# A change to a kernel

A Trainium2 kernel in raw Bass. Each change is traced through the code before it is run; then its result is given, and at the end why.

## The inputs

From the reference program:

~~~python
D_MODEL = 1024
BATCH = 1
SEQ = 256
DEPTH = 2
N_MEM = 256
EPS = 1e-6
A_WIDTH = 512
CONV_WIDTH = 3
POOL_WINDOWS = (2, 4, 8, 16)
POOL_GROUP = 128
B_WIDTH = 512
C_HEADS = 8
C_LATENT = 128
C_HEAD_DIM = 64
IDX_HEADS = 8
IDX_DIM = 64
DSA_TOPK_MAX = 256
Q_BLOCK = 128
REL_BUCKETS = 32
REL_MAX_DIST = 128
D_HEADS = 4
D_KEY = 128
D_VAL = 128
CHUNK = 64
X_HEADS = 4
X_HEAD_DIM = 256
N_KEYS = 128
N_EXPERTS = 16384
PEER_HEADS = 8
PEER_QDIM = 256
PEER_HALF = 128
PEER_TOPK = 16
PEER_BLOCK = 128
EVEN_SPLITS = (512, 512, 512, 512)
ODD_SPLITS = (1024, 128, 512, 64, 8, 512, 512, 512, 512)
EVEN_IN = 2048
ODD_IN = 3784
MIX_WIDTH = 1024
BLOCK = 128
MLA_HEADS = 8
MLA_Q_LORA = 256
MLA_KV_LORA = 128
MLA_NOPE = 64
MLA_ROPE = 32
MLA_V = 64
ROPE_BASE = 10000.0
DIL_HEADS = 8
DIL_HEAD_DIM = 64
DIL_PATTERNS = ((128, 1), (512, 4), (2048, 16))
SWA_Q_HEADS = 16
SWA_KV_HEADS = 2
SWA_HEAD_DIM = 64
SWA_WINDOW = 128
D_FF = -(-8 * D_MODEL // (3 * 256)) * 256
N_ODD = DEPTH // 2
def setup_inputs(seed=0):
    out = dict(first_inputs(seed))
    for name, value in second_inputs(seed + 1).items():
        if name != "x":
            out[name + "_2"] = value
    return out
def setup_inputs(seed=0):
    import zlib
    import numpy as np
    out = dict(_drawn_inputs(seed))
    spreads = {}
    factors = {'even_pool_scale': 2.901,
     'odd_kv_norm': 8.0,
     'odd_hg_norm': 6.684,
     'mem_norm': 5.988,
     'xattn_norm': 7.456,
     'peer_norm': 4.487,
     'e_q_norm_2': 7.498,
     'e_kv_norm_2': 4.002,
     'ffn_norm_2': 2.745,
     'o_sinks_2': 3.558}
    for name, (base, spread) in spreads.items():
        noise = np.random.default_rng([zlib.crc32(name.encode()), seed]).standard_normal(out[name].shape)
        drawn = base * np.exp(spread * noise) if base else spread * noise
        out[name] = __import__('jax').numpy.asarray(drawn.astype(out[name].dtype))
    for name, factor in factors.items():
        out[name] = (out[name] * factor).astype(out[name].dtype)
    return out
~~~

## The kernel

This version passes the check below. Parts that the changes do not touch are left out, as marked.

~~~python
from contextlib import ExitStack
import concourse.bass as bass
from concourse import mybir
import numpy as np
P = 128
T = 256
NT = T // P
D = 1024
DC = D // P
EPS = 1e-6
BLK = 1024
SLOTS = 2
NBUF = 4
BANKS = 4
ALL_BANKS = 8
FAR = -3.0e38
GONE = -3.3e38
NEG = -1.0e30
N_KEYS = 128
KTOP = 16
PH = 8
DSA_TOPK = 64
D_FF = 2816
FC = D_FF // P
LEVELS = (1, 2, 4, 8, 16, 32, 64, 128)
# ... lines 26 to 28 left out
ALU = mybir.AluOpType
ACT = mybir.ActivationFunctionType
AX = mybir.AxisListType
VECS = [("mix_norm", 16), ("xattn_norm", 16), ("peer_norm", 16), ("mem_norm", 8), ("final_norm", 8),
# ... lines 33 to 39 left out
NVEC = _n
CST = {"ident": 0, "ones": 128, "iota": 256}
NCST = 384
NORMS = [("mix0", DC, "mix_norm", 0), ("mem", DC, "mem_norm", 0), ("x0", DC, "xattn_norm", 0),
# ... lines 44 to 47 left out
NORM_NO = {n[0]: i for i, n in enumerate(NORMS)}
ADDS = {"mix0": "even_out", "x0": "x0o", "peer0": None, "mix1": "odd_out", "x1": "x1o", "peer1": None,
        "mix2": "e_out", "ffn0": "ffn0d", "mix3": "o_out", "ffn1": "ffn1d"}
def attention_items(kind):
    heads = {"x0": 4, "x1": 4, "dsa": 8, "mla": 16, "swa": 16}[kind]
    return [(h, tt) for h in range(heads) for tt in range(NT)]
ATT_LAG_PT, ATT_LAG_O = 2, 5
DEEP = 4
AHEAD = 40
POOLED = AHEAD + 3
def plan_groups():
    groups, blocks = [], []
    def g(key, reader):
        groups.append((key, reader))
    def lin(name, n, reader, per=1):
        for m in range(n):
            g((name, m), reader)
            for b in range(per):
                blocks.append(((name, m, b), (name, m)))
    def att(kind, reader):
        items = attention_items(kind)
        for i in range(len(items) + ATT_LAG_O):
            if i < len(items):
                g((kind, "S", i), reader)
            if 0 <= i - ATT_LAG_PT < len(items):
                g((kind, "PT", i - ATT_LAG_PT), "act")
            if 0 <= i - ATT_LAG_O < len(items):
                g((kind, "O", i - ATT_LAG_O), "dve")
        for tt in range(NT):
            for half in range(2):
                g((kind, "OT", tt, half), "both")
    def norm(name):
        g(("norm", name), "act")
    def keys_values(l):
        x = f"x{l}"
        lin(x + "k", 8, "act")
        if l == 0:
            norm(x)
        for hh in range(2):
            for tt in range(NT):
                g((x + "v", hh, tt), "act")
            for kp in range(4):
                blocks.append(((x + "v", hh, kp), (x + "v", hh, NT - 1)))
    def cross(l):
        x = f"x{l}"
        if l == 0:
            keys_values(0)
        else:
            norm(x)
        lin(x + "q", 8, "act")
        att(x, "act")
        lin(x + "o", 8, "dve")
# ... lines 100 to 190 left out
    def ffn(l):
        norm(f"ffn{l}")
        for m in range(FC):
            g((f"ffn{l}gu", m, 0), "act")
            g((f"ffn{l}gu", m, 1), "dve")
            for b in range(2):
                blocks.append(((f"ffn{l}gu", m, b), (f"ffn{l}gu", m, b)))
        lin(f"ffn{l}d", 8, "dve", per=3)
    ffn(0)
    norm("mix3")
    lin("swa_in", 9, "act")
    blocks.append((("sv",), ("sv", NT - 1)))
    for tt in range(NT):
        g(("sv", tt), "act")
# ... lines 205 to 211 left out
def build_stacks(nc, x, mem, vecs, cst, w_stream, iw_w, sinks, rel_bias, c_cnt, c_neg, c_masks, c_bucket,
                 c_rope, c_dil, c_swa, out):
    groups, blocks = plan_groups()
    NO = {key: n for n, (key, _) in enumerate(groups)}
    BNO = {key: n for n, (key, _) in enumerate(blocks)}
# ... lines 217 to 219 left out
    seen, rank = {"act": 0, "dve": 0}, []
# ... lines 221 to 223 left out
    bank_of, before, holder, turn = [], [], {}, 0
    for n, (key, _) in enumerate(groups):
# ... lines 226 to 232 left out
    with ExitStack() as ctx:
        def sb(name, shape, dt=F32):
            return ctx.enter_context(nc.sbuf_tensor(name, shape, dt))
        def sem(name):
            return ctx.enter_context(nc.semaphore(name))
        def stage(*wanted):
            with ExitStack() as scope:
                held = [scope.enter_context(nc.sbuf_tensor(name, [P] + list(shape), dt)) for name, shape, dt in wanted]
                return [t[tuple([slice(None)] * (len(w[1]) + 1))] for t, w in zip(held, wanted)]
        AR = 32768 - DC * T
# ... lines 243 to 303 left out
        root_sb = act_out[:, 0, :]
# ... lines 305 to 310 left out
        small = sb("small", [P, 96])
        eps = small[:, 80:81]
        lbv = sb("lbv", [P, 24])
        psum = [ctx.enter_context(nc.psum_tensor(f"bank{i}", [P, 512], F32)) for i in range(ALL_BANKS)]
        psacc = psum[BANKS:]
        relb_dram = nc.dram_tensor("relb_rows", [P, 8, 512], F32, kind="Internal").ap()
        h_dram = nc.dram_tensor("h_parked", [2, P, DC, T], F32, kind="Internal").ap()
        act_dram = nc.dram_tensor("act_parked", [N_KEYS, P, T], F32, kind="Internal").ap()
        x1k_dram = nc.dram_tensor("x1k_parked", [P, 8, T], F32, kind="Internal").ap()
        x1v_dram = nc.dram_tensor("x1v_parked", [P, 2, 1024], F32, kind="Internal").ap()
        FULL = slice(None)
        hn, memn, pr_q, wgt = (hnH, hnL), (memH, memL), (pr_qH, pr_qL), (wgtH, wgtL)
        ident, ones, iota = con[:, 0:128], con[:, 128:256], con[:, 256:384]
        def V(name, c):
            return vec[:, VOFF[name] + c:VOFF[name] + c + 1]
        def spread(ap, axis, n):
            u = ap.unsqueeze(axis)
            shape = list(u.shape)
            shape[axis] = n
            return u.broadcast_to(shape)
        group_done = sem("group_done")
        read_by = {"act": sem("read_by_act"), "dve": sem("read_by_dve")}
# ... lines 333 to 353 left out
        lb_max, lb_exp = sem("lb_max"), sem("lb_exp")
        hg_sig, hg_ln, hg_diff, hg_exp, hg_prod = [sem(n) for n in ("hg_sig", "hg_ln", "hg_diff", "hg_exp", "hg_prod")]
        ho_sq_s, silu_s, hg_y = sem("ho_squares"), sem("hg_silu"), sem("hg_y")
        ckv_sq_s, ckvn_s, rel_used = sem("ckv_sq"), sem("ckvn"), sem("rel_used")
        cq_sq_s, mla_n, mla_qk, ff_low = sem("cq_sq"), sem("mla_normed"), sem("mla_qk"), sem("ff_low")
        eps_set, sink_set = sem("eps_set"), sem("sink_set")
        out_done = sem("out_done")
        def freed_by(b):
            return blocks[b][1]
        def last_read(b):
            key = freed_by(b)
            if key[0] == "act":
                return len(groups)
            return NO[(f"peer{key[1]}slotT", NT - 1)] if key[0] == "peer" else NO[key]
        def split_high(eng, b, i=0):
            eng.wait_ge(slot_in[b // 2 % SLOTS], i * 16 + 16 * (b // 4 + 1))
            if b >= NBUF:
                key = freed_by(b - NBUF)
                if key[0] == "act":
                    eng.wait_ge(u_done, i * 4 + (key[1] * N_KEYS + key[2] + 1))
                elif key[0] == "peer":
                    eng.wait_ge(v_done, i * 4 + (key[1] * N_KEYS + key[2] + 1))
                else:
                    eng.wait_ge(group_done, NO[key] + 1)
            eng.activation(wH[:, b % NBUF, :], raw(b), ACT.Copy).then_inc(w_high, 1)
        pools = [range(BNO[(f"peer{l}q", 8, 0)], BNO[(f"peer{l}u", 0)] + POOLED) for l in range(2)]
        def split_low(eng, b, i=0):
            if isinstance(i, int) and any(b in (r.start, r.stop) for r in pools):
                eng.wait_ge(w_low, b)
            eng.wait_ge(w_high, i * 4 + (b + 1))
            eng.tensor_tensor(wL[:, b % NBUF, :], raw(b), wH[:, b % NBUF, :].bitcast(F32),
                              ALU.subtract).then_inc(w_low, 1)
        def raw(b):
            return ring[:, b // 2 % SLOTS, b % 2 * BLK:(b % 2 + 1) * BLK]
        fed = {}
        def feed(eng, n):
            if id(eng) not in fed:
                return
            nxt, split, own = fed[id(eng)]
            while nxt < len(blocks) and (nxt < NBUF or last_read(nxt - NBUF) < n):
                if own(nxt):
                    split(eng, nxt)
                nxt += 1
            fed[id(eng)][0] = nxt
        def read_of(eng, key):
            n = NO[key]
            feed(eng, n)
            eng.wait_ge(read_by[reader[n]], rank[n])
        def filled(eng, key):
            feed(eng, NO[key])
            eng.wait_ge(group_done, NO[key] + 1)
            return psum[bank_of[NO[key]]]
        att_base, probs_base, _b, _q = {}, {}, 0, 0
# ... lines 407 to 410 left out
        def att_span(kind, tt):
            return T if kind in ("x0", "x1") else (tt + 1) * P
        ATT_SCALE = {"x0": 256 ** -0.5, "x1": 256 ** -0.5, "dsa": 128 ** -0.5, "swa": 64 ** -0.5}
        def att_scale(kind, hd):
            if kind == "mla":
                return 96 ** -0.5 if hd < 8 else 64 ** -0.5
            return ATT_SCALE[kind]
        def att_bias(kind, hd, tt):
            if kind == "dsa":
                return od_relb[:, tt * 8 + hd, :]
            if kind == "mla":
                return ml_neg[:, tt, :] if hd < 8 else ml_dil[:, (hd - 8) * 2 + tt, :]
            return sw_bias[:, hd * 2 + tt, :]
        ATT_V = {"x0": 256, "x1": 256, "dsa": 128, "mla": 64, "swa": 64}
        def probs_done(eng, kind, j):
            if kind in ("x0", "x1"):
                read_of(eng, (kind, "S", j))
            else:
                feed(eng, NO[(kind, "S", j)])
                eng.wait_ge(att_probs, probs_base[kind] + j + 1)
        def added(eng, name, c=DC - 1):
            if name in ("peer0", "peer1"):
                read_of(eng, (name + "turned", c))
            else:
                read_of(eng, (ADDS[name], c))
# ... lines 436 to 520 left out
        def _(pe):
            at = [0]
            stands = [0]
            def bank(key):
                n = NO[key]
                assert n == at[0], (key, n, at[0])
                at[0] += 1
                reused(n)
                return psum[bank_of[n]]
            def reused(n):
                if before[n] is not None:
                    pe.wait_ge(read_by[reader[before[n]]], rank[before[n]])
            def w(key):
                b = BNO[key]
                if b >= stands[0]:
                    stands[0] = b + 1
                    pe.wait_ge(w_low, b + 1)
                return wH[:, b % NBUF, :], wL[:, b % NBUF, :]
            def product(dst, left, right, start, stop):
                (lh, ll), (rh, rl) = left, right
                pe.matmul(dst, lh, rh, start=start, stop=False, skip_group_check=True)
                pe.matmul(dst, lh, rl, start=False, stop=False, skip_group_check=True)
                return pe.matmul(dst, ll, rh, start=False, stop=stop, skip_group_check=True)
            def both(pair, *ix):
                return pair[0][ix], pair[1][ix]
            def norm(name, parts, ready, base):
                ps = bank(name)
                for c, part in enumerate(parts):
                    pe.wait_ge(ready, base + c + 1)
                    last = pe.matmul(ps[:, 0:T], ones, part, start=(c == 0), stop=(c == len(parts) - 1))
                last.then_inc(group_done, 1)
            def rms(name):
                i = NORM_NO[name]
                norm(("norm", name), [sq[:, c, :] for c in range(DC)], sq_done, DC * i)
            def normed(name, c):
                pe.wait_ge(hn_done, DC * NORM_NO[name] + c + 1)
            def lin(name, ms, src, nk=DC, per=1, width=P, rows=T, first=None):
                for m in ms:
                    ps = bank((name, m))
                    for k in range(nk):
                        blk = w((name, m, k // 8))
                        if first is not None and m == ms[0]:
                            first(k)
                        last = product(ps[0:width, 0:T], both(blk, FULL, slice(k % 8 * width, (k % 8 + 1) * width)),
                                       both(src, FULL, k), k == 0, k == nk - 1)
                    last.then_inc(group_done, 1)
            def token_major(keys, wkeys, src, cols=512):
                for tt, key in enumerate(keys):
                    ps = bank(key)
                    for k in range(DC):
                        per = DC // len(wkeys)
                        rhs = both(w(wkeys[k // per]), FULL, slice(k % per * cols, (k % per + 1) * cols))
                        last = product(ps[:, 0:cols], both(src, FULL, k, slice(tt * P, (tt + 1) * P)), rhs,
                                       k == 0, k == DC - 1)
                    last.then_inc(group_done, 1)
            def attention(kind, q_of, k_of, v_of):
                items = attention_items(kind)
                base = att_base[kind]
                hv = ATT_V[kind]
                for i in range(len(items) + ATT_LAG_O):
                    if i < len(items):
# ... lines 582 to 585 left out
                        for c in range(len(qs)):
                            last = pe.matmul(ps[:, 0:span], qs[c][:, tt * P:(tt + 1) * P], ks[c][:, 0:span],
                                             start=(c == 0), stop=(c == len(qs) - 1))
                        last.then_inc(group_done, 1)
                    j = i - ATT_LAG_PT
                    if 0 <= j < len(items):
# ... lines 592 to 594 left out
                        for s in range(att_span(kind, tt) // P):
                            last = pe.transpose(ps[:, s * P:(s + 1) * P], att_P[:, j % DEEP, s * P:(s + 1) * P], ident)
                        last.then_inc(group_done, 1)
                    j = i - ATT_LAG_O
                    if 0 <= j < len(items):
# ... lines 600 to 615 left out
            def keys_values(l):
                x = f"x{l}"
                lin(x + "k", range(8), memn)
                if l == 0:
                    rms(x)
                for hh in range(2):
                    token_major([(x + "v", hh, tt) for tt in range(NT)], [(x + "v", hh, kp) for kp in range(4)], memn)
# ... lines 623 to 638 left out
            def peer(l):
# ... lines 640 to 658 left out
                def evacuated(b):
                    pe.wait_ge(read_by[reader[held[b]]], rank[held[b]])
                def acts(i, c):
                    if isinstance(i, int) and 4 * i + c < BANKS:
                        evacuated(c)
                    else:
                        pe.wait_ge(u_read, i * 4 + (l * N_KEYS + c + 1 - BANKS))
                    pe.wait_ge(w_low, i * 4 + (b0 + c + 1))
                    blk = both((wH, wL), FULL, (b0 + c) % NBUF)
                    for k in range(DC):
                        last = product(psum[c % BANKS][:, 0:T], both(blk, FULL, slice(k * P, (k + 1) * P)),
                                       both(hn, FULL, k), k == 0, k == DC - 1)
                    last.then_inc(u_done, 1)
                def tokens(i, j):
                    if not isinstance(i, int):
                        pe.wait_ge(g_read, i * 4 + (l * T // 4 + j + 1 - BANKS))
                    elif j >= NT:
                        evacuated(BANKS + j)
                    pe.wait_ge(onehots, i * 4 + (l * T // 4 + j + 1))
                    for m in range(4):
                        k = (4 * j + m) % 8
                        last = pe.matmul(psacc[j][:, m * P:(m + 1) * P], onehot[:, k, :], onehot[:, 8 + k, :],
                                         start=True, stop=True)
                    last.then_inc(g_done, 1)
                def outs(i, c):
                    pe.wait_ge(wgt_low, i * 4 + (l * N_KEYS + c + 1))
                    pe.wait_ge(w_low, i * 4 + (b0 + N_KEYS + c + 1))
                    blk = both((wH, wL), FULL, (b0 + N_KEYS + c) % NBUF)
                    for tt in range(NT):
                        for half in range(2):
                            last = product(psacc[2 * tt + half][:, :],
                                           both(wgt, FULL, c % 2, slice(tt * P, (tt + 1) * P)),
                                           both(blk, FULL, slice(half * 512, (half + 1) * 512)),
                                           isinstance(i, int) and (i, c) == (0, 0), False)
                    last.then_inc(v_done, 1)
# ... lines 694 to 698 left out
                for tt in range(NT):
                    ps = bank((p + "slotT", tt))
                    pe.wait_ge(picks, NT * l + tt + 1)
                    for k, src in enumerate((pr_g[tt], pr_i1[tt], pr_i2[tt])):
                        last = pe.transpose(ps[:, k * P:(k + 1) * P], src.rearrange("p a b -> p (a b)"), ident)
                    last.then_inc(group_done, 1)
                for j in range(4):
                    acts(0, AHEAD + j)
# ... lines 707 to 721 left out
                for half in range(2):
                    for by in (act_sums, dve_sums):
                        pe.wait_ge(by, 2 * l + half + 1)
                    for c in range(4 * half, 4 * half + 4):
                        ps = bank((p + "turned", c))
                        for tt in range(NT):
                            last = pe.transpose(ps[:, tt * P:(tt + 1) * P], sums[:, tt, c * P:(c + 1) * P], ident)
                        last.then_inc(group_done, 1)
            def ffn(l):
                f = f"ffn{l}"
                rms(f)
                for m in range(FC):
                    for s in range(2):
                        ps = bank((f + "gu", m, s))
                        blk = w((f + "gu", m, s))
                        for k in range(DC):
                            if m == 0 and s == 0:
                                normed(f, k)
                            last = product(ps[:, 0:T], both(blk, FULL, slice(k * P, (k + 1) * P)), both(hn, FULL, k),
                                           k == 0, k == DC - 1)
                        last.then_inc(group_done, 1)
                pe.wait_ge(ff_low, FC * (l + 1))
                lin(f + "d", range(8), (ff_aH, ff_aL), nk=FC)
            pe.wait_ge(con_in, 32)
            rms("mix0")
            lin("even_in", range(8), hn, first=lambda k: normed("mix0", k))
            rms("mem")
            lin("even_in", range(8, 16), hn)
            for j in range(4):
                ps = bank(("pool", j))
                pe.wait_ge(pooled, j + 1)
                product(ps[:, 0:T], both(w(("pool",)), FULL, slice(j * P, (j + 1) * P)),
                        both((poolH, poolL), FULL, j), True, True).then_inc(group_done, 1)
            read_of(pe, ("pool", 3))
            pe.wait_ge(ev_y, 4)
# ... lines 757 to 765 left out
            for tt in range(NT):
                ps = bank(("iw", tt))
                for k in range(DC):
                    for part in hn:
                        last = pe.matmul(ps[:, 0:8], part[:, k, tt * P:(tt + 1) * P].bitcast(F32), iww[:, k, :],
                                         start=(k == 0 and part is hn[0]), stop=(k == DC - 1 and part is hn[1]))
                last.then_inc(group_done, 1)
            ps = bank(("ckvT",))
            pe.wait_ge(ckvn_s, 1)
# ... lines 775 to 801 left out
            for hd in range(4):
                last = pe.matmul(ps[:, hd * P:(hd + 1) * P], kl[:, hd * P:(hd + 1) * P], ql[:, hd * P:(hd + 1) * P],
                                 start=True, stop=True)
            last.then_inc(group_done, 1)
            read_of(pe, ("level256",))
            read_of(pe, ("level", LEVELS[-1], 1))
            read_of(pe, ("hi", 1))
            for hd in range(4):
# ... lines 810 to 813 left out
                pe.matmul(ps[:, P:T], od_hi[:, 1, c], hg_S[:, hd * 2 + 1, :], start=False,
                          stop=True).then_inc(group_done, 1)
            for hd in range(4):
                norm(("ho_sq", hd), [sq[:, hd, :]], ho_sq_s, hd)
# ... lines 818 to 820 left out
            for j in range(4):
                ps = bank(("yc", j))
                for e in range(2):
                    hd = 2 * j + e
                    last = product(ps[:, 0:T], both(w(("uv",)), FULL, slice(hd * P, (hd + 1) * P)),
                                   both((att_OTH, att_OTL), FULL, hd), e == 0, e == 1)
                last.then_inc(group_done, 1)
            read_of(pe, ("yc", 3))
            pe.wait_ge(hg_y, 4)
            lin("odd_out", range(8), (od_yH, od_yL))
            cross(1)
            peer(1)
            rms("final")
            rms("mix2")
            n96 = [3, 4]
            for m in range(13):
                lin("mla_in", [m], hn, width=96 if m in n96 else P,
                    first=(lambda k: normed("mix2", k)) if m == 0 else None)
                if m == 6:
                    norm(("cq_sq",), [sq[:, 0, :], sq[:, 1, :]], cq_sq_s, 0)
                if m == 8:
                    norm(("ckv2_sq",), [sq[:, 2, :]], cq_sq_s, 2)
            token_major([("vb", tt) for tt in range(NT)], [("vb", kp) for kp in range(4)], hn)
            pe.wait_ge(mla_n, 3)
            for b in range(4):
                for e in range(2):
                    for s in range(2):
                        ps = bank(("uq", 2 * b + e, s))
                        blk = w(("uq", b))
                        for k in range(2):
                            o = ((e * 2 + s) * 2 + k) * 96
                            last = product(ps[0:96, 0:T], both(blk, FULL, slice(o, o + 96)),
                                           both((ml_nH, ml_nL), FULL, k), k == 0, k == 1)
                        last.then_inc(group_done, 1)
            for hd in range(8):
                ps = bank(("uk", hd))
                product(ps[0:96, 0:T], both(w(("uk",)), FULL, slice(hd * 96, (hd + 1) * 96)),
                        both((ml_nH, ml_nL), FULL, 2), True, True).then_inc(group_done, 1)
            for tt in range(NT):
                ps = bank(("va", tt))
                product(ps[:, :], both((ml_nH, ml_nL), FULL, 2, slice(tt * P, (tt + 1) * P)),
                        both(w(("va",)), FULL, slice(0, 512)), True, True).then_inc(group_done, 1)
            read_of(pe, ("va", 1))
            pe.wait_ge(mla_qk, 8)
            def half_rows(buf, c, lo):
                return buf[64 * lo:64 * lo + 64, c, :]
# ... lines 867 to 885 left out
        def _(act):
            links, reads, splits = [0], [0], [0]
            fed[id(act)] = [0, split_high, lambda b: True]
            def link(ins):
                links[0] += 1
                ins.then_inc(chain_a, 1)
                act.wait_ge(chain_a, links[0])
            def take(key):
                assert reader[NO[key]] == "act" and rank[NO[key]] == reads[0] + 1, key
                reads[0] += 1
                return filled(act, key)
            def root(key, n):
                ps = take(key)
                act.activation(root_sb, ps[:, 0:T], ACT.Sqrt, bias=eps,
                               scale=1.0 / n).then_inc(read_by["act"], 1)
            def high(dst, src, key=None):
                if key:
                    read_of(act, key)
                else:
                    splits[0] += 1
                    act.wait_ge(values, splits[0])
                act.activation(dst, src, ACT.Copy).then_inc(highs, 1)
            def high_of(key, dst, scale=1.0, src=lambda ps: ps[:, 0:T]):
                ps = filled(act, key)
                act.activation(dst, src(ps), ACT.Copy, scale=scale).then_inc(bank_high, 1)
            def squares(name):
                i = NORM_NO[name]
                src = mem_raw if name == "mem" else h
                for c in range(DC):
                    if name == "mem":
                        act.wait_ge(mem_in, 16)
                    elif name == "mix0":
                        act.wait_ge(x_in, 16)
                    elif name == "mix2":
                        act.wait_ge(hn_done, DC * NORM_NO["final"] + c + 1)
                    else:
                        adds = {"final": "peer1", "final2": "ffn1"}.get(name)
                        order = list(ADDS)
                        added(act, adds or order[order.index(name) - 1], c)
                    if i and c == 0:
                        act.wait_ge(hn_done, DC * i)
                    act.activation(sq[:, c, :], src[:, c, :], ACT.Square).then_inc(sq_done, 1)
                root(("norm", name), D)
                if name not in ("final", "final2"):
                    for c in range(DC):
                        high((memH if name == "mem" else hnH)[:, c, :], sq[:, c, :])
            def copy(key, dst, rows=P, cols=T):
                ps = take(key)
                act.activation(dst, ps[0:rows, 0:cols], ACT.Copy).then_inc(read_by["act"], 1)
            def attention(kind):
                items = attention_items(kind)
                base = att_base[kind]
                for i in range(len(items) + ATT_LAG_O):
                    if i < len(items):
# ... lines 940 to 946 left out
                        if i >= DEEP:
                            act.wait_ge(group_done, NO[(kind, "PT", i - DEEP)] + 1)
                        if i >= 8:
                            read_of(act, (kind, "O", i - 8))
                        nmax, total = small[:, i % 8:i % 8 + 1], small[:, 8 + i % 8:9 + i % 8]
                        if kind in ("x0", "x1"):
                            act.activation(att_P[:, i % DEEP, 0:span], ps[:, 0:span], ACT.Exp, bias=nmax,
                                           scale=att_scale(kind, hd), accum_out=total).then_inc(read_by["act"], 1)
                        else:
                            ext = span + (1 if kind == "swa" else 0)
# ... lines 957 to 984 left out
            def peer(l):
# ... lines 986 to 1007 left out
                def acted(i, c):
                    act.wait_ge(u_done, i * 4 + (l * N_KEYS + c + 1))
                    if l or not isinstance(i, int) or 4 * i + c >= 2:
                        act.wait_ge(act_parked[c % 2], i * 32 + 16 * (l * N_KEYS // 2 + c // 2))
                    act.activation(act_out[:, c % 2, :], psum[c % BANKS][:, 0:T],
                                   ACT.Gelu_apprx_tanh).then_inc(u_read, 1)
                    split_high(act, b0 + NBUF + c, i)
                    act.wait_ge(u_read, i * 4 + (l * N_KEYS + c + 1))
                    act.dma_start(act_dram[bass.ds(i * 4 + c, 1)].rearrange("a p t -> p a t"),
                                  act_out[:, c % 2, :].unsqueeze(1)).then_inc(act_parked[c % 2], 16)
                def gated(i, j):
                    act.wait_ge(g_done, i * 4 + (l * T // 4 + j + 1))
                    act.activation(gates[:, :, bass.ds(i * 16 + 4 * j, 4)],
                                   psacc[j][:, :].rearrange("p (t n) -> p n t", t=4), ACT.Copy).then_inc(g_read, 1)
                def acts_back(i, c):
                    act.wait_ge(act_parked[c % 2], i * 32 + 16 * (l * N_KEYS // 2 + c // 2 + 1))
                    act.dma_start(act_in[:, c % 4, :].unsqueeze(1), act_dram[bass.ds(i * 4 + c, 1)].rearrange(
                        "a p t -> p a t")).then_inc(act_back[c % 4], 16)
                def weights_high(i, c):
                    act.wait_ge(weighted, i * 4 + (l * N_KEYS + c + 1))
                    if not isinstance(i, int) or 4 * i + c >= 2:
                        act.wait_ge(v_done, i * 4 + (l * N_KEYS + c - 1))
                    act.activation(wgtH[:, c % 2, :].unsqueeze(1), gates[:, bass.ds(i * 4 + c, 1), :],
                                   ACT.Copy).then_inc(wgt_high, 1)
# ... lines 1032 to 1041 left out
                for tt in range(NT):
                    ps = take((p + "slotT", tt))
                    act.activation(slotT[:, :, tt * P:(tt + 1) * P], ps[:, 0:3 * P].rearrange("p (a b) -> p a b", a=3),
                                   ACT.Copy).then_inc(read_by["act"], 1)
                act.wait_ge(h_parked, 16 * (l + 1))
                for buf in kv_parked:
# ... lines 1048 to 1067 left out
                        acts_back(i, 8 + j)
                        split_high(act, b0 + N_KEYS + 6 + j, i)
                for c in range(N_KEYS - 5, N_KEYS - 1):
                    weights_high(0, c + 1)
                    if c + 3 < N_KEYS:
                        split_high(act, b0 + N_KEYS + 3 + c)
                fed[id(act)][0] = b0 + 2 * N_KEYS
                act.wait_ge(v_done, (l + 1) * N_KEYS)
                for half in range(2):
                    act.activation(sums[:, 0, half * 512:(half + 1) * 512], psacc[half][:, :],
                                   ACT.Copy).then_inc(act_sums, 1)
            def ffn(l):
                f = f"ffn{l}"
                squares(f)
                for m in range(FC):
                    ps = take((f + "gu", m, 0))
                    if m >= 2:
                        read_of(act, (f + "gu", m - 2, 1))
                    act.activation(ff_s[:, m % 2, :], ps[:, 0:T], ACT.Silu).then_inc(read_by["act"], 1)
                    if m:
                        high(ff_aH[:, m - 1, :], ff_f[:, (m - 1) % 2, :], (f + "gu", m - 1, 1))
                high(ff_aH[:, FC - 1, :], ff_f[:, (FC - 1) % 2, :], (f + "gu", FC - 1, 1))
# ... lines 1090 to 1189 left out
        def _(dve):
            links, reads, splits = [0], [0], [0]
            fed[id(dve)] = [0, split_low, lambda b: not any(b in r for r in pools)]
            def link(ins):
                links[0] += 1
                ins.then_inc(chain_v, 1)
                dve.wait_ge(chain_v, links[0])
            def take(key):
                assert reader[NO[key]] == "dve" and rank[NO[key]] == reads[0] + 1, key
                reads[0] += 1
                return filled(dve, key)
            def root(key):
                read_of(dve, key)
                link(dve.reciprocal(root_sb, root_sb))
            def low(dst, src, part):
                splits[0] += 1
                dve.wait_ge(highs, splits[0])
                return dve.tensor_tensor(dst, src, part.bitcast(F32), ALU.subtract)
            def low_of(key, dst, part, src=lambda ps: ps[:, 0:T]):
                ps = take(key)
                dve.wait_ge(bank_high, both_no[key] + 1)
                dve.tensor_tensor(dst, src(ps), part.bitcast(F32), ALU.subtract).then_inc(read_by["dve"], 1)
            def rms(name):
                _, _, gain, col = NORMS[NORM_NO[name]]
                src = mem_raw if name == "mem" else h
                dst = h if name == "final" else sq
                H, L = (memH, memL) if name == "mem" else hn
                whole = name in ("final", "final2")
                root(("norm", name))
                for c in range(DC + 1):
                    if c < DC:
                        dve.scalar_tensor_tensor(dst[:, c, :], src[:, c, :], V(gain, col + c), root_sb,
                                                 ALU.mult, ALU.mult).then_inc(hn_done if whole else values, 1)
                    if c and not whole:
                        low(L[:, c - 1, :], sq[:, c - 1, :], H[:, c - 1, :]).then_inc(hn_done, 1)
            def add(name):
                for m in range(DC):
                    ps = take((ADDS[name], m))
                    dve.tensor_tensor(h[:, m, :], h[:, m, :], ps[:, 0:T], ALU.add).then_inc(read_by["dve"], 1)
            def attention(kind):
                items = attention_items(kind)
                base = att_base[kind]
                hv = ATT_V[kind]
                for i in range(len(items) + ATT_LAG_O):
                    if i < len(items):
# ... lines 1235 to 1242 left out
                        if kind in ("x0", "x1"):
                            ps = filled(dve, (kind, "S", i))
                            link(dve.tensor_reduce(mx, ps[:, 0:span], AX.X, ALU.max))
                            dve.tensor_scalar(nmax, mx, -scale, None, ALU.mult).then_inc(att_logits, 1)
                        else:
                            ps = take((kind, "S", i))
                            L = att_L[:, i % DEEP, :]
# ... lines 1250 to 1275 left out
            def peer(l):
# ... lines 1277 to 1338 left out
                def rows(i, j):
                    if not isinstance(i, int) or j >= 2:
                        dve.wait_ge(g_done, i * 4 + (l * T // 4 + j - 1))
                    for m in range(4):
                        k = (4 * j + m) % 8
                        tok = i * 16 + (4 * j + m)
                        dve.tensor_scalar(onehot[:, k, :], iota, slotT[:, 2, bass.ds(tok, 1)], None, ALU.is_equal)
                        last = dve.tensor_scalar(onehot[:, 8 + k, :], iota, slotT[:, 1, bass.ds(tok, 1)],
                                                 slotT[:, 0, bass.ds(tok, 1)], ALU.is_equal, ALU.mult)
                    last.then_inc(onehots, 1)
                def weigh(i, c):
                    dve.wait_ge(act_back[c % 4], i * 16 + 16 * (l * N_KEYS // 4 + c // 4 + 1))
                    row = gates[:, bass.ds(i * 4 + c, 1), :]
                    dve.tensor_tensor(row, act_in[:, c % 4, :].unsqueeze(1), row, ALU.mult).then_inc(weighted, 1)
                def weights_low(i, c):
                    dve.wait_ge(wgt_high, i * 4 + (l * N_KEYS + c + 1))
                    dve.tensor_tensor(wgtL[:, c % 2, :].unsqueeze(1), gates[:, bass.ds(i * 4 + c, 1), :],
                                      wgtH[:, c % 2, :].bitcast(F32).unsqueeze(1), ALU.subtract).then_inc(wgt_low, 1)
# ... lines 1357 to 1375 left out
                for c in range(N_KEYS - 4, N_KEYS - 1):
                    if c + 2 < N_KEYS:
                        weigh(0, c + 2)
                    weights_low(0, c + 1)
                    if c + 3 < N_KEYS:
                        split_low(dve, b0 + N_KEYS + 3 + c)
                fed[id(dve)][0] = b0 + 2 * N_KEYS
                dve.wait_ge(v_done, (l + 1) * N_KEYS)
                for half in range(2):
                    dve.tensor_copy(sums[:, 1, half * 512:(half + 1) * 512], psacc[2 + half][:, :]).then_inc(dve_sums, 1)
                dve.wait_ge(h_back_in, 16 * (l + 1))
                for c in range(DC):
                    ps = take((p + "turned", c))
                    dve.tensor_tensor(h[:, c, :], h_back[:, c, :], ps[:, 0:T], ALU.add).then_inc(read_by["dve"], 1)
            def cross(l):
                x = f"x{l}"
                rms(x)
                attention(x)
                add(x)
            def ffn(l):
                f = f"ffn{l}"
                rms(f)
                for m in range(FC):
                    read_of(dve, (f + "gu", m, 0))
                    ps = take((f + "gu", m, 1))
                    if m >= 2:
                        dve.wait_ge(ff_low, l * FC + m - 1)
                    dve.tensor_tensor(ff_f[:, m % 2, :], ff_s[:, m % 2, :], ps[:, 0:T],
                                      ALU.mult).then_inc(read_by["dve"], 1)
                    if m:
                        low(ff_aL[:, m - 1, :], ff_f[:, (m - 1) % 2, :], ff_aH[:, m - 1, :]).then_inc(ff_low, 1)
                low(ff_aL[:, FC - 1, :], ff_f[:, (FC - 1) % 2, :], ff_aH[:, FC - 1, :]).then_inc(ff_low, 1)
                add(f)
            dve.wait_ge(con_in, 32)
# ... lines 1410 to 1490 left out
            def keep_level(li, lv):
                mask = spread(hg_mask[:, li, :].bitcast(U32), 1, 4)
                for half in range(2):
                    ps = take(("level", lv, half))
                    dve.copy_predicated(hg_S[:, half * 4:half * 4 + 4, :], mask,
                                        ps[:, :].rearrange("p (a b) -> p a b", a=4)).then_inc(read_by["dve"], 1)
            def eight_more():
                for tt in range(NT):
                    last = dve.max(small[:, 64 + 8 * tt:72 + 8 * tt], od_sc[:, tt, :])
                link(last)
                for tt in range(NT):
                    last = dve.match_replace(od_sc[:, tt, :], small[:, 64 + 8 * tt:72 + 8 * tt], od_sc[:, tt, :], GONE)
                link(last)
# ... lines 1504 to 1507 left out
                    def halves(buf, odd):
                        return buf.rearrange("p (n o s) -> p n o s", o=2, s=s)[:, :, odd, :]
# ... lines 1510 to 1529 left out
            QX = hg_QL[0][:, 0:512].rearrange("p (h s) -> p h s", s=P)
            KX = hg_KL[0][:, 0:512].rearrange("p (h s) -> p h s", s=P)
# ... lines 1532 to 1624 left out
    def cut(wt, cols, width=P):
        part = wt[:, cols]
        return part.reshape(-1, P, part.shape[1]).transpose(1, 0, 2).reshape(P, -1)
    def chunk(wt, m):
        return cut(wt, slice(m * P, (m + 1) * P))
# ... lines 1630 to 1642 left out
    groups, blocks = plan_groups()
    out = np.zeros((len(blocks), P, BLK), np.float32)
    for n, (key, _) in enumerate(blocks):
# ... lines 1646 to 1652 left out
        elif name in ("x0k", "x1k"):
            b = chunk(a["xattn_wkv"][int(name[1])], m)
        elif name in ("x0v", "x1v"):
            wv = a["xattn_wkv"][int(name[1])][:, D + m * 512:D + (m + 1) * 512]
            b = cut(wv[key[2] * 256:(key[2] + 1) * 256], slice(None))
        elif name in ("x0q", "x1q"):
            b = chunk(a["xattn_wq"][int(name[1])], m)
        elif name in ("x0o", "x1o"):
            b = chunk(a["xattn_wo"][int(name[1])], m)
        elif name in ("peer0q", "peer1q"):
            b = chunk(a["peer_wq"][int(name[4])], m)
        elif name in ("peer0key", "peer1key"):
            keys = a["peer_keys"][int(name[4])].reshape(16, P, P)[8 * m:8 * m + 8]
            b = keys.transpose(2, 0, 1).reshape(P, -1)
        elif name in ("peer0u", "peer1u"):
            u = a["peer_u"][int(name[4])][m * P:(m + 1) * P]
            b = u.reshape(P, DC, P).transpose(2, 1, 0).reshape(P, -1)
        elif name in ("peer0v", "peer1v"):
# ... lines 1671 to 1701 left out
        elif name in ("ffn0gu", "ffn1gu"):
            b = chunk(a["f_w_gate_up_2"][int(name[3])], key[2] * FC + m)
        elif name in ("ffn0d", "ffn1d"):
# ... lines 1705 to 1720 left out
def kernel(**inputs):
# ... lines 1722 to 1724 left out
    def columns(v):
        return np.ascontiguousarray(v).reshape(-1, P).T
    def feature_major(v):
        return np.ascontiguousarray(v.reshape(T, DC, P).transpose(2, 1, 0))
# ... lines 1729 to 1738 left out
    for name, v in arrays.items():
        v = np.ascontiguousarray(v)
        sent["in_" + name] = v
        aps[name] = nc.dram_tensor("in_" + name, v.shape, mybir.dt.from_np(v.dtype), kind="ExternalInput").ap()
    aps["out"] = nc.dram_tensor("out_0", (P, DC, T), F32, kind="ExternalOutput").ap()
# ... lines 1744 to 1748 left out
~~~

## The check

Each version is built for the chip and then run in the instruction-level simulator with its race detector on. The run must end, and the outputs must be finite and agree with the reference within bounds. A version can fail by a data race, a semaphore race, a deadlock, NaN or inf, wrong values, a read of memory that it has not written, or a refusal by the build. The simulator fills memory that was never written with NaN and refuses most reads of bytes that still belong to an earlier tile.

## Change 1, to the kernel above

~~~diff
--- before.py
+++ after.py
@@ -55,6 +55,7 @@
 DEEP = 4
 AHEAD = 40
 POOLED = AHEAD + 3
+LEAD = 3
 def plan_groups():
     groups, blocks = [], []
     def g(key, reader):
@@ -195,7 +196,10 @@
             g((f"ffn{l}gu", m, 1), "dve")
             for b in range(2):
                 blocks.append(((f"ffn{l}gu", m, b), (f"ffn{l}gu", m, b)))
-        lin(f"ffn{l}d", 8, "dve", per=3)
+        for m in range(8):
+            g((f"ffn{l}d", m), "dve")
+            for b in range(3):
+                blocks.append(((f"ffn{l}d", m, b), ("ffd", l, m, b) if b < 2 else (f"ffn{l}d", m)))
     ffn(0)
     norm("mix3")
     lin("swa_in", 9, "act")
@@ -357,13 +361,15 @@
         ckv_sq_s, ckvn_s, rel_used = sem("ckv_sq"), sem("ckvn"), sem("rel_used")
         cq_sq_s, mla_n, mla_qk, ff_low = sem("cq_sq"), sem("mla_normed"), sem("mla_qk"), sem("ff_low")
         eps_set, sink_set = sem("eps_set"), sem("sink_set")
-        out_done = sem("out_done")
+        out_done, ffd_done = sem("out_done"), sem("ffn_down_block_done")
         def freed_by(b):
             return blocks[b][1]
         def last_read(b):
             key = freed_by(b)
             if key[0] == "act":
                 return len(groups)
+            if key[0] == "ffd":
+                return NO[(f"ffn{key[1]}d", key[2])] - 0.5
             return NO[(f"peer{key[1]}slotT", NT - 1)] if key[0] == "peer" else NO[key]
         def split_high(eng, b, i=0):
             eng.wait_ge(slot_in[b // 2 % SLOTS], i * 16 + 16 * (b // 4 + 1))
@@ -373,6 +379,8 @@
                     eng.wait_ge(u_done, i * 4 + (key[1] * N_KEYS + key[2] + 1))
                 elif key[0] == "peer":
                     eng.wait_ge(v_done, i * 4 + (key[1] * N_KEYS + key[2] + 1))
+                elif key[0] == "ffd":
+                    eng.wait_ge(ffd_done, 16 * key[1] + 2 * key[2] + key[3] + 1)
                 else:
                     eng.wait_ge(group_done, NO[key] + 1)
             eng.activation(wH[:, b % NBUF, :], raw(b), ACT.Copy).then_inc(w_high, 1)
@@ -555,14 +563,26 @@
             def normed(name, c):
                 pe.wait_ge(hn_done, DC * NORM_NO[name] + c + 1)
             def lin(name, ms, src, nk=DC, per=1, width=P, rows=T, first=None):
-                for m in ms:
+                ms = list(ms)
+                lead = ms[0:LEAD] if first is not None else []
+                held = [bank((name, m)) for m in lead]
+                for k in range(nk if lead else 0):
+                    for m, ps in zip(lead, held):
+                        blk = w((name, m, 0))
+                        if m == lead[0]:
+                            first(k)
+                        last = product(ps[0:width, 0:T], both(blk, FULL, slice(k * width, (k + 1) * width)),
+                                       both(src, FULL, k), k == 0, k == nk - 1)
+                        if k == nk - 1:
+                            last.then_inc(group_done, 1)
+                for m in ms[len(lead):]:
                     ps = bank((name, m))
                     for k in range(nk):
                         blk = w((name, m, k // 8))
-                        if first is not None and m == ms[0]:
-                            first(k)
                         last = product(ps[0:width, 0:T], both(blk, FULL, slice(k % 8 * width, (k % 8 + 1) * width)),
                                        both(src, FULL, k), k == 0, k == nk - 1)
+                        if nk > DC and k in (7, 15):
+                            last.then_inc(ffd_done, 1)
                     last.then_inc(group_done, 1)
             def token_major(keys, wkeys, src, cols=512):
                 for tt, key in enumerate(keys):
@@ -730,16 +750,24 @@
             def ffn(l):
                 f = f"ffn{l}"
                 rms(f)
-                for m in range(FC):
-                    for s in range(2):
-                        ps = bank((f + "gu", m, s))
+                pairs = [(m, s) for m in range(FC) for s in range(2)]
+                held = [bank((f + "gu", m, s)) for m, s in pairs[0:LEAD]]
+                for k in range(DC):
+                    for (m, s), ps in zip(pairs, held):
                         blk = w((f + "gu", m, s))
-                        for k in range(DC):
-                            if m == 0 and s == 0:
-                                normed(f, k)
-                            last = product(ps[:, 0:T], both(blk, FULL, slice(k * P, (k + 1) * P)), both(hn, FULL, k),
-                                           k == 0, k == DC - 1)
-                        last.then_inc(group_done, 1)
+                        if (m, s) == (0, 0):
+                            normed(f, k)
+                        last = product(ps[:, 0:T], both(blk, FULL, slice(k * P, (k + 1) * P)), both(hn, FULL, k),
+                                       k == 0, k == DC - 1)
+                        if k == DC - 1:
+                            last.then_inc(group_done, 1)
+                for m, s in pairs[LEAD:]:
+                    ps = bank((f + "gu", m, s))
+                    blk = w((f + "gu", m, s))
+                    for k in range(DC):
+                        last = product(ps[:, 0:T], both(blk, FULL, slice(k * P, (k + 1) * P)), both(hn, FULL, k),
+                                       k == 0, k == DC - 1)
+                    last.then_inc(group_done, 1)
                 pe.wait_ge(ff_low, FC * (l + 1))
                 lin(f + "d", range(8), (ff_aH, ff_aL), nk=FC)
             pe.wait_ge(con_in, 32)
@@ -833,9 +861,9 @@
             rms("final")
             rms("mix2")
             n96 = [3, 4]
-            for m in range(13):
-                lin("mla_in", [m], hn, width=96 if m in n96 else P,
-                    first=(lambda k: normed("mix2", k)) if m == 0 else None)
+            lin("mla_in", range(3), hn, first=lambda k: normed("mix2", k))
+            for m in range(3, 13):
+                lin("mla_in", [m], hn, width=96 if m in n96 else P)
                 if m == 6:
                     norm(("cq_sq",), [sq[:, 0, :], sq[:, 1, :]], cq_sq_s, 0)
                 if m == 8:
@@ -895,7 +923,13 @@
                 reads[0] += 1
                 return filled(act, key)
             def root(key, n):
-                ps = take(key)
+                if key[0] == "norm":
+                    assert rank[NO[key]] == reads[0] + 1, key
+                    reads[0] += 1
+                    act.wait_ge(group_done, NO[key] + 1)
+                    ps = psum[bank_of[NO[key]]]
+                else:
+                    ps = take(key)
                 act.activation(root_sb, ps[:, 0:T], ACT.Sqrt, bias=eps,
                                scale=1.0 / n).then_inc(read_by["act"], 1)
             def high(dst, src, key=None):
@@ -911,6 +945,7 @@
             def squares(name):
                 i = NORM_NO[name]
                 src = mem_raw if name == "mem" else h
+                act.activation(small[:, 81:82], eps, ACT.Sqrt)
                 for c in range(DC):
                     if name == "mem":
                         act.wait_ge(mem_in, 16)
@@ -929,6 +964,8 @@
                 if name not in ("final", "final2"):
                     for c in range(DC):
                         high((memH if name == "mem" else hnH)[:, c, :], sq[:, c, :])
+                        if c == 1:
+                            feed(act, NO[("norm", name)] + 1)
             def copy(key, dst, rows=P, cols=T):
                 ps = take(key)
                 act.activation(dst, ps[0:rows, 0:cols], ACT.Copy).then_inc(read_by["act"], 1)
@@ -1071,7 +1108,9 @@
                     weights_high(0, c + 1)
                     if c + 3 < N_KEYS:
                         split_high(act, b0 + N_KEYS + 3 + c)
-                fed[id(act)][0] = b0 + 2 * N_KEYS
+                for b in range(b0 + 2 * N_KEYS, b0 + 2 * N_KEYS + 3):
+                    split_high(act, b)
+                fed[id(act)][0] = b0 + 2 * N_KEYS + 3
                 act.wait_ge(v_done, (l + 1) * N_KEYS)
                 for half in range(2):
                     act.activation(sums[:, 0, half * 512:(half + 1) * 512], psacc[half][:, :],
@@ -1215,8 +1254,14 @@
                 dst = h if name == "final" else sq
                 H, L = (memH, memL) if name == "mem" else hn
                 whole = name in ("final", "final2")
-                root(("norm", name))
+                n = NO[("norm", name)]
+                if name in ("mem", "x0"):
+                    feed(dve, n)
+                dve.wait_ge(read_by["act"], rank[n])
+                link(dve.reciprocal(root_sb, root_sb))
                 for c in range(DC + 1):
+                    if c == 3:
+                        feed(dve, n + 1)
                     if c < DC:
                         dve.scalar_tensor_tensor(dst[:, c, :], src[:, c, :], V(gain, col + c), root_sb,
                                                  ALU.mult, ALU.mult).then_inc(hn_done if whole else values, 1)
@@ -1379,7 +1424,9 @@
                     weights_low(0, c + 1)
                     if c + 3 < N_KEYS:
                         split_low(dve, b0 + N_KEYS + 3 + c)
-                fed[id(dve)][0] = b0 + 2 * N_KEYS
+                for b in range(b0 + 2 * N_KEYS, b0 + 2 * N_KEYS + 3):
+                    split_low(dve, b)
+                fed[id(dve)][0] = b0 + 2 * N_KEYS + 3
                 dve.wait_ge(v_done, (l + 1) * N_KEYS)
                 for half in range(2):
                     dve.tensor_copy(sums[:, 1, half * 512:(half + 1) * 512], psacc[2 + half][:, :]).then_inc(dve_sums, 1)
~~~

### Trace

**1. The hunks in order.**
- `LEAD = 3` is added.
- In the plan, `ffn{l}d` blocks 0 and 1 now carry the freeing key `("ffd", l, m, b)`.
- Semaphore `ffd_done` is added, with a branch in `last_read` (`NO - 0.5`) and one in `split_high`.
- PE `lin` runs the first three groups interleaved over k when `first` is given, and increments `ffd_done` at k 7 and 15.
- PE `ffn` interleaves its first three gate/up groups.
- `mla_in` groups 0 to 2 go through one `lin` call.
- ACT `root` no longer feeds for norm keys. `squares` gains a Sqrt into `small[:, 81:82]` and a feed after c == 1.
- After the peer loop, ACT and DVE each split three more blocks.
- DVE `rms` feeds first only for mem and x0, and again at c == 3.

**2. Counts of `ffd_done`.** FC = 22, so k runs 0..21. Block 0 covers k 0..7, block 1 covers 8..15 and block 2 covers 16..21. `if nk > DC and k in (7, 15)` puts one increment on the third matmul of products 7 and 15. Each is the last reader of its block in that group. A layer gives 8 × 2 = 16. The wait `16 * key[1] + 2 * key[2] + key[3] + 1` is 1 for (0,0,0), 8 for (0,3,1), 16 for (0,7,1) and 17 for (1,0,0). The Trainium skill's TensorE page states that matmuls start and complete in program order, so the count identifies the block. Instruction k = 21 carries only `group_done`. The counts agree.

**3. Can the earlier split of down blocks close a cycle?** Block (1,1) lies four after (0,0), and (1,2) four after (0,1). At n = NO[d,0], `NO - 0.5 < n` lets both engines split (1,1) and (1,2). ACT reaches this in `added(act, "ffn0", 0)` and DVE in `take`. ACT then waits for `ffd_done` 1 and 2. PE needs only blocks (0,0) and (0,1) for those. Their predecessors are gate/up (20,0) and (20,1), which were fed at earlier groups.
For a middle c, (c,2) follows (c-1,1) and was fed at n of c-1, before group c needs it. At c = 7 the swa blocks behind (7,0) and (7,1) wait for 15 and 16, and PE reaches both without later blocks. The wait stands before the overwrite of `wH`, and `split_low` waits on `w_high`, so both halves are covered.

**4. The interleaved `lin`.** `held = [bank((name, m)) for m in lead]` takes three groups in plan order, so `assert n == at[0]` holds. Is one of the three banks the bank of another lead group? The allocation lines 226 to 232 are left out. The printed parts show eight banks and a `turn`, with nothing suggesting a repeat within three groups. The waits in `reused` concern groups already issued, whose readers run in rank order.

The weights occupy three of four buffers: `w` waits for `w_low` b+1, b+2, b+3 on the first k and then passes by `stands`. No buffer is recycled until these groups increment `group_done`, because the freeing keys are the groups themselves. Each bank gets its own start at k = 0, so no accumulation group in one bank clears another's bits. `slice(k * width, ...)` equals the old slice since k < 8. `mla_in` 0 to 2 are 128 wide, and 96 begins at 3.

**5. Are three lead blocks available without a lead group completing?** Their predecessors are b0-4, b0-3 and b0-2, all of earlier groups. For even_in these are blocks 0..2, with no predecessor. For x0q, if it leads (its PE call is left out), the predecessors are the x0v half 1 blocks, freed by ("x0v", 1, 1). ACT's `take` of q 0 feeds them, and DVE feeds at `filled(dve, ("x0", "S", 0))`. Both feeds precede their waits for the group.

**6. The new feed positions in a norm.** ACT: high(0), high(1), then feed to norm + 1. DVE: values 1, 2, 3, with low(0) needing highs 1 and low(1) needing highs 2, then a feed at c == 3. ACT's feed needs values 2, which DVE gave in trip c = 1. If the ring must be refilled within ACT's feed, it needs DVE's `split_low`; DVE reaches c == 3 needing only highs 2, already issued. The freeing groups are at most the norm, which is done. PE's wait for `normed` 1 also precedes c == 3. No cycle arises.

**7. Feeds removed before the norm.** Can PE be short of a block for a group ahead of the norm?
- ACT: the rank assertion forces every ACT-read group before the norm, earlier norms apart, to have been taken, which fed. DVE-read additions are fed by `added`.
- DVE: x0k is read by ACT, hence the kept `feed(dve, n)` for x0, and mem likewise. ffn, mix3 and final2 follow DVE-read additions, fed in `take`. mix2 follows final, and final follows "turned".

The position of `keys_values(1)` in the plan is left out. If it stood directly before a norm other than x0, DVE would starve PE. No printed line puts it there.

**8. Norm "final".** ACT feeds nothing there, while DVE feeds to n + 1 at c == 3. The blocks concerned are the three split explicitly and the fourth, whose predecessor is peer v 127 with `last_read` = slotT. ACT fed that in `added(act, "peer1", 0)`, before squares. DVE's `w_high` wait is met.

**9. The three splits after peer.** Block b0+256 follows v 124, whose wait is `v_done` 128l + 125; the next two wait for 126 and 127. ACT has by then issued `weights_high(0, 127)` (c = 126), and DVE `weights_low(0, 127)` and the split of b0+255 (c = 124). PE can therefore finish through v 127. Block 255 sits in the fourth buffer and is untouched. `fed` becomes +259 on both engines. The blocks lie outside both `pools` ranges, so `w_low` has one incrementing engine there. Whether the weight stream may deliver these blocks before the sums are taken depends on the sync engine's loop that fills `ring`, which is left out. Its supply is seen only through `slot_in`.

**10. The Sqrt on `eps`.** `root` already reads `eps` as bias and holds no `eps_set` wait, nor does `squares`. That wait must therefore stand before `squares("mix0")` or inside no printed helper, so the new read is covered equally if it stands before the call. Column 81 is within 96 columns. Printed uses are 0..15, 64..79 and 80; other uses are left out. No printed line reads 81. Repeated writes to it come from one engine, whose queue is strict FIFO by the Trainium skill's PSUM page. Issue order alone is not completion, but each pair is separated by ACT's wait on the norm group, which depends on `sq_done` increments issued after the first write. The operands are SBUF fp32, legal for ScalarE.

**11. The ffn lead.** Groups (0,0), (0,1), (1,0) finish at k = 7 in that order, so `group_done` rises in order. ACT takes (0,0), and DVE waits for its read and takes (0,1). Block (2,1) and later ones wait on completed groups. `normed(f, k)` stands before the first read of column k of `hn`, and the other two groups follow on the same queue.

**12. Weighing.** No printed line yields a fault. The riskiest new access is the overwrite of a down-projection weight buffer inside its own group, closed by `eng.wait_ge(ffd_done, 16 * key[1] + 2 * key[2] + key[3] + 1)`. The remaining risks are a starved norm or a stream order in left-out lines, either of which would hang, and column 81. The forecast is that the version will pass.

Verdict before the run: it passes the check (chance of passing: 80 in 100).

### Result

The version deadlocked.

~~~text
DeadlockException: Deadlock detected!
simulate(): machine quiescent with 54 timeline(s) still parked — deadlock:
  core 0 I-104: parked on SemWait { wait: SyncWait { sync_type: semaphore, id: 102, ant_name: Some("read_by_dve"), wait_mode: sem_ge_imm, wait_value: Some(32), wait_reg: None }, receive_overhead_ns: 8 }
  core 0 I-12494: parked on SemWait { wait: SyncWait { sync_type: semaphore, id: 109, ant_name: Some("values"), wait_mode: sem_ge_imm, wait_value: Some(13), wait_reg: None }, receive_overhead_ns: 8 }
  core 0 I-16412: parked on SemWait { wait: SyncWait { sync_type: semaphore, id: 106, ant_name: Some("w_high"), wait_mode: sem_ge_imm, wait_value: Some(12), wait_reg: None }, receive_overhead_ns: 7 }
[cut]
~~~

## Trying a fix

`I-16412` is DVE in `split_low` of block 11 (`w_high` 12); `I-12494` is ACT in `high` (`values` 13), likely the first `high` of "mem". `I-104`, `read_by_dve` 32, is likely a bystander. PE's order gives even_in 7 number 8 and norm "mem" number 9. The kept `feed(dve, n)` has 8 < 9 and splits block 11. ACT's last take fed only to 8, so to block 10; changed `root` no longer feeds, and its next feed follows `high` 1, whose values DVE has yet to give. "x0" has the same cycle after x0k 7. Before a norm DVE may feed only as far as ACT has, to `n - 1`. That keeps the deferral, unlike feeding ACT in `root`, and also serves any norm preceded by ACT-read groups in left-out lines.

~~~diff
--- before.py
+++ after.py
@@ -1256,6 +1256,6 @@
                 whole = name in ("final", "final2")
                 n = NO[("norm", name)]
-                if name in ("mem", "x0"):
-                    feed(dve, n)
+                if n:
+                    feed(dve, n - 1)
                 dve.wait_ge(read_by["act"], rank[n])
                 link(dve.reciprocal(root_sb, root_sb))
~~~

Feeding to `n - 1` asks only for high splits that ACT issued in its take or `added` of the group before the norm. It still supplies every block that PE needs through that group. Block 11 then moves to the feeds after `high` 1 and at `c == 3`. Norm 0 is excluded, since ACT has split nothing there. The remaining risk is a hidden fault: the three splits after peer against the left-out weight stream, or column 81. Chance of passing: 74 in 100.

The patched version passed the check.

The run confirms that the cycle is gone (the patched version was not run on a chip). The patch cures the fault and keeps the deferred feeds. The hunk covers every norm but the first, so no norm is proven alone; serving left-out groups is a guess. "in its take or `added` of the group before the norm" fails for mix2: that group is norm final, where ACT's `root` feeds nothing, but no block is freed there.

## Why change 1 failed

The rule comes from the code: `split_low` needs ACT's `split_high` of the same block first. Before the change, `root` called `take`, whose `filled` ran `feed(act, n)` for the norm ahead of ACT's first wait for that norm's values, so DVE's feed to the same n was met. The same waits would hang a chip (not run), since the circle is in the kernel's own semaphores.

The trace in hindsight. Step 6 went wrong. It tested only DVE's feed at `c == 3` against ACT's at `c == 1` and closed with "No cycle arises". For mem and x0, DVE has an earlier feed, ahead of its first `values` increment. Step 7 quoted that feed as the line that keeps PE supplied, but never asked who provides `w_high` for the blocks it admits.

Step 7's "which fed" is true for the blocks that PE needs ahead of the norm, but those takes do not feed ACT as far as the kept `feed(dve, n)` asks. Running both engines' `feed` calls around mem with n = 8, 9 and 10 would have shown DVE one block ahead of ACT. The strict comparison, the order of PE's calls and the moved ACT feed were all printed.

Step 12 said "No printed line yields a fault", which is false. It named starvation at a norm as a remaining risk, but tied it to lines left out and did not name this cycle.

To carry over. When paired feeds on two engines are moved, list for each call site the highest block that each engine has split. Check that the engine waiting for the other's half is never asked for a block that the other splits only after receiving data which the waiting engine gives later than that feed. Data given before the feed does no harm, as at `c == 3`.
